# A change to a kernel

A Trainium2 kernel in Tile for eight cores. Each change is traced through the code before it is run; then its result is given, and at the end why.

## The inputs

From the reference program:

~~~python
D_MODEL = 2048
BATCH = 1
SEQ = 256
DEPTH = 1
GRID_W = 64
MEM_LEN = 256
EPS = 1e-6
NA_HEADS = 8
NA_HEAD_DIM = 128
NA_WIDTH = NA_HEADS * NA_HEAD_DIM
NA_ROWS_MAX = 8
NA_COLS = 16
MLA_HEADS = 8
MLA_Q_RANK = 512
MLA_KV_RANK = 256
MLA_NOPE_DIM = 128
MLA_ROPE_DIM = 64
MLA_V_DIM = 128
MLA_QK_DIM = MLA_NOPE_DIM + MLA_ROPE_DIM
MLA_WIDTH = MLA_HEADS * MLA_V_DIM
ROPE_THETA = 10000.0
Q_BLOCK = 128
D_MIX = NA_WIDTH + MLA_WIDTH
IN_WIDTH = 3 * NA_WIDTH + MLA_Q_RANK + MLA_KV_RANK + MLA_ROPE_DIM
X_HEADS = 4
X_HEAD_DIM = D_MODEL // X_HEADS
D_FF = ((8 * D_MODEL + 3 * 256 - 1) // (3 * 256)) * 256
kernel_name = "hybrid_natten_mla_encoder"
_drawn_inputs = setup_float32
def setup_float32(seed: int = 0) -> dict:
    key = jax.random.key(0)
    ks = jax.random.split(key, 24)
    def dense(k, shape, fan_in):
        return jax.random.normal(k, shape, jnp.float32) * (fan_in ** -0.5)
    def gain(k, shape):
        return 1.0 + 0.02 * jax.random.normal(k, shape, jnp.float32)
    L = DEPTH
    return {
        "x": jax.random.normal(ks[0], (BATCH, SEQ, D_MODEL), jnp.float32),
        "mem": jax.random.normal(ks[1], (BATCH, MEM_LEN, D_MODEL), jnp.float32),
        "ln_mix": gain(ks[2], (L, D_MODEL)),
        "w_in": dense(ks[3], (L, D_MODEL, IN_WIDTH), D_MODEL),
        "q_norm": gain(ks[4], (L, MLA_Q_RANK)),
        "kv_norm": gain(ks[5], (L, MLA_KV_RANK)),
        "w_uq": dense(ks[6], (L, MLA_Q_RANK, MLA_HEADS * MLA_QK_DIM), MLA_Q_RANK),
        "w_ukv": dense(ks[7], (L, MLA_KV_RANK, MLA_HEADS * (MLA_NOPE_DIM + MLA_V_DIM)), MLA_KV_RANK),
        "na_rpb": 0.1 * jax.random.normal(ks[8], (L, NA_HEADS, 2 * NA_ROWS_MAX - 1, 2 * NA_COLS - 1), jnp.float32),
        "na_out_norm": gain(ks[9], (L, NA_WIDTH)),
        "mla_out_norm": gain(ks[10], (L, MLA_WIDTH)),
        "w_out": dense(ks[11], (L, D_MIX, D_MODEL), D_MIX),
        "ln_mem": gain(ks[12], (L, D_MODEL)),
        "mem_norm": gain(ks[13], (L, D_MODEL)),
        "w_xq": dense(ks[14], (L, D_MODEL, D_MODEL), D_MODEL),
        "w_xk": dense(ks[15], (L, D_MODEL, D_MODEL), D_MODEL),
        "w_xv": dense(ks[16], (L, D_MODEL, D_MODEL), D_MODEL),
        "w_xo": dense(ks[17], (L, D_MODEL, D_MODEL), D_MODEL),
        "ln_ffn": gain(ks[18], (L, D_MODEL)),
        "w_gate": dense(ks[19], (L, D_MODEL, D_FF), D_MODEL),
        "w_up": dense(ks[20], (L, D_MODEL, D_FF), D_MODEL),
        "w_down": dense(ks[21], (L, D_FF, D_MODEL), D_FF),
        "final_norm": gain(ks[22], (D_MODEL,)),
    }
def setup_float32(seed=0):
    import zlib
    import numpy as np
    out = dict(_drawn_inputs(seed))
    spreads = {}
    factors = {'q_norm': 5.442,
     'kv_norm': 3.457,
     'na_out_norm': 5.333,
     'mla_out_norm': 5.487,
     'ln_mem': 8.0,
     'mem_norm': 8.0,
     'ln_ffn': 5.115,
     'final_norm': 2.828}
    for name, (base, spread) in spreads.items():
        noise = np.random.default_rng([zlib.crc32(name.encode()), seed]).standard_normal(out[name].shape)
        drawn = base * np.exp(spread * noise) if base else spread * noise
        out[name] = __import__('jax').numpy.asarray(drawn.astype(out[name].dtype))
    for name, factor in factors.items():
        out[name] = (out[name] * factor).astype(out[name].dtype)
    return out
def setup_inputs():
    return {k: jnp.asarray(v).astype(jnp.bfloat16) for k, v in setup_float32(0).items()}
~~~

## The kernel

This version passes the check below. Parts that the changes do not touch are left out, as marked.

~~~python
import numpy as np
from concourse import mybir, bass
F16 = mybir.dt.float16
F32 = mybir.dt.float32
BF = mybir.dt.bfloat16
AF = mybir.ActivationFunctionType
OP = mybir.AluOpType
AX = mybir.AxisListType
ALL = ("core_a", "core_b", "hbm")
EPS = 1e-6
def input_shard_spec():
    col = (None, None, ALL)
    return {
        "w_uq": col, "w_ukv": col, "w_out": col,
        "w_xq": col, "w_xk": col, "w_xv": col, "w_xo": col,
        "w_gate": col, "w_up": col, "w_down": (None, ALL, None),
        "na_rpb": (None, ALL, None, None),
        "na_out_norm": (None, ALL), "mla_out_norm": (None, ALL),
        "ln_mem": (None, ALL), "ln_ffn": (None, ALL),
    }
def _tables():
    i = np.arange(128)
# ... lines 23 to 25 left out
    rope = np.concatenate([np.tile(cos, (4, 1)), np.tile(np.concatenate([sin, -sin], 0), (2, 1))], 1)
# ... lines 27 to 31 left out
    R, p = i // 16, i % 16
# ... lines 33 to 36 left out
    J = np.zeros((128, 128), np.float16)
# ... lines 38 to 51 left out
def _pack(d):
    off, o = {}, 0
    for k, v in d.items():
        off[k] = (o, v.shape[1])
        o += v.shape[1]
    return np.concatenate(list(d.values()), 1), off
def kernel(tc, ins, outs):
    nc = tc.nc
    V, A, T, S, Q = nc.vector, nc.scalar, nc.tensor, nc.sync, nc.gpsimd
    rope_np, s8_np, d16 = _tables()
    b16, o16 = _pack(d16)
    t_rope = nc.inline_tensor(rope_np, name="tabrope")
    t_s8 = nc.inline_tensor(s8_np, name="tabsel8")
    t16 = nc.inline_tensor(b16, name="tab16")
    t_id = nc.inline_tensor(np.eye(128, dtype=np.float16), name="tabid")
    G = [list(range(8))]
    W = {k: v[0] for k, v in ins.items() if k != "final_norm"}
    out = outs[0][0]
    SYNC = mybir.DependencyInfo(mybir.DependencyClass.Sync, mybir.DependencyReason.DATA)
    DEPTH = 4
    ET = mybir.EngineType
    ENG = {ET.PE, ET.Activation, ET.DVE, ET.Pool, ET.SP}
    with tc.sbuf_pool(name="perm", bufs=1) as PP, tc.psum_pool(name="ps", bufs=8) as PSP:
        def psum():
            return PSP.tile([128, 512], F32, name="psb", tag="psb")
        cur = [PP]
        def sb(shape, dt, name, tag=None):
            return cur[0].tile(shape, dt, name=name, tag=tag or name)
        c_all = sb([128, 8, 2, 256], F16, "c_all")
        ssc = sb([8, 256], F32, "ssc")
        y_all = [[sb([128, 8, 128], F16, f"y_all{q}{m}") for m in range(2)] for q in range(2)]
        ssy = [[sb([8, 128], F32, f"ssy{q}{m}") for m in range(2)] for q in range(2)]
        u1_all = [sb([128, 8, 2, 128], F16, f"u1_all{q}") for q in range(2)]
        ss1 = [sb([8, 128], F32, f"ss1{q}") for q in range(2)]
        s_all = [sb([128, 256], F32, f"s_all{q}") for q in range(2)]
        o_all = [sb([128, 8, 16, 16], F16, f"o_all{q}") for q in range(2)]
# ... lines 88 to 91 left out
        f_all = [u1_all[q][:].rearrange("p a b c -> p a (b c)").bitcast(BF) for q in range(2)]
        v_all = sb([128, 8, 2, 256], F16, "v_all")
        shared = [c_all, ssc, *y_all[0], *y_all[1], *ssy[0], *ssy[1], *u1_all, *ss1, *s_all, *o_all, *ss2, *x2r, v_all]
        NS = 40
        with tc.collective(replica_groups=G, shared_outs=[t[:] for t in shared], sems=NS) as cc, tc.manual_schedule(engines=ENG):
            sems = list(cc.sems)
            def xch(dst, src, kind, pat):
                sem = sems.pop(0)
                inc = cc.remote_dma_broadcast_einops(dst, src, remote_sem=sem, **{kind: pat})
                cc.wait_inc(sem, inc, acquire=[dst])
            stream = []
            def wload(dst, src):
                d = S.dma_start(out=dst, in_=src)
                if len(stream) >= DEPTH:
                    tc.add_manual_dep(d.ins, stream[-DEPTH].ins.name, SYNC, reason="bounded DMA queue")
                stream.append(d)
            def rows(ap):
                return ap.rearrange("(k p) c -> p k c", p=128)
            def wload_k(tile, src, step):
                v = rows(src)
                n = v.shape[1]
                for k in range(0, n, step):
                    wload(tile[:, k:k + step, :], v[:, k:k + step, :])
            id16 = sb([128, 128], F16, "id16")
            id32 = sb([128, 128], F32, "id32")
            k16 = sb([128, b16.shape[1]], F16, "k16")
            k8 = sb([8, 4, 128], F32, "k8")
            sel32 = sb([128, 2, 128], F32, "sel32")
            def D(n):
                o, w = o16[n]
                return k16[:, o:o + w]
            w_out = sb([128, 16, 256], BF, "w_out")
            w_xq = sb([128, 16, 256], BF, "w_xq")
# ... lines 125 to 131 left out
            kxT = sb([128, 2, 256], F16, "kxT")
            def rsqrt(dst, src, scale=1.0):
                n = dst.shape[0]
                A.activation(dst, src, AF.Ln, bias=epst[0:n, :], scale=scale)
                A.activation(dst, dst, AF.Exp, scale=-0.5)
            def rstd_bcast(parts, sel, name):
                ps = psum()
                n = 0
                for ssd in parts:
                    w = ssd.shape[1]
                    T.matmul(ps[:, n:n + w], k8[:, sel, :], ssd, start=True, stop=True)
                    n += w
                r = sb([128, n], F32, name)
                rsqrt(r[:], ps[:, 0:n])
                return r
            def softmax_a(ps, name, scale=None):
                nm = sb([128, 1], F32, name + "nm")
                p = sb([128, 256], F16, name + "p")
                rs = sb([128, 1], F32, name + "rs")
                V.reduce_max(nm[:], ps[:, 0:256], axis=AX.X, negate=True)
                if scale is None:
                    A.activation(p[:], ps[:, 0:256], AF.Exp, bias=nm[:], accum_out=rs[:])
                else:
                    V.tensor_tensor(nm[:], nm[:], scale, op=OP.mult)
                    A.activation(p[:], ps[:, 0:256], AF.Exp, bias=nm[:], scale=scale, accum_out=rs[:])
                V.reciprocal(rs[:], rs[:])
                dg = sb([128, 128], F16, name + "dg")
                V.tensor_scalar(dg[:], id16[:], rs[:], None, op0=OP.mult)
                return p, dg, name
            def softmax_b(h):
                p, dg, name = h
                pt = psum()
                pT = sb([128, 2, 128], F16, name + "pT")
                for kt in range(2):
                    T.matmul(pt[:, kt * 128:(kt + 1) * 128], p[:, kt * 128:(kt + 1) * 128], dg[:], start=True, stop=True)
                V.tensor_copy(pT[:].rearrange("p a b -> p (a b)"), pt[:, 0:256])
                return pT
            def ssq_a(src, name):
                t = sb(list(src.shape), BF, "sq" + name)
                A.activation(t[:], src, AF.Square)
                return t
            def ssq_b(t, name, dst):
                shp = list(t.shape)
                ps = psum()
                w = shp[-1]
                if len(shp) == 3:
                    for c in range(shp[1]):
                        T.matmul(ps[0:1, 0:w], onesb[:], t[:, c, :], start=(c == 0), stop=(c == shp[1] - 1))
                else:
                    T.matmul(ps[0:1, 0:w], onesb[:], t[:], start=True, stop=True)
                r = sb([1, w], F32, "ssr" + name)
                cp = V.tensor_copy(r[:], ps[0:1, 0:w])
                xch(dst[:], r[:], "repeat", "R p t -> S (R p) t")
                return cp
            with tc.sbuf_pool(name="early", bufs=1) as EP, tc.sbuf_pool(name="early2", bufs=1) as EQ:
                cur[0] = EP
                w_c = EP.tile([128, 16, 128], BF, name="w_c")
                w_qkv = EP.tile([128, 3, 16, 128], BF, name="w_qkv")
                w_uq = EP.tile([128, 4, 192], BF, name="w_uq")
                w_ukv = EP.tile([128, 2, 256], BF, name="w_ukv")
                rope_t = EP.tile([128, 2, 256], F32, name="rope_t")
                brev = EP.tile([128, 2, 256], BF, name="brev")
                x_sb = EP.tile([128, 2, 2048], BF, name="x_sb", tag="xin")
                jk = EP.tile([128, 1024], BF, name="jk")
                grow = EP.tile([16, 128], BF, name="grow")
                grow2 = EP.tile([32, 128], BF, name="grow2")
                warm = jk
                ones32 = EP.tile([128, 128], F32, name="ones32")
                A.dma_start(out=id16[:], in_=t_id[:, :])
                S.dma_start(out=grow[:], in_=W["ln_mix"].rearrange("(k p) -> k p", p=128))
                for q in range(2):
                    for h in range(2):
                        wload(x_sb[:, q, h * 1024:(h + 1) * 1024], W["x"][q * 128:(q + 1) * 128, h * 1024:(h + 1) * 1024])
                A.preload_act_table_set("natural_log_exp_and_others")
                V.memset(warm[:, 0:512], 0.0)
                V.memset(onesb[:], 1.0)
                V.memset(epst[:], EPS)
                V.memset(grow2[:], 1.0)
                V.memset(ones32[:], 1.0)
                def warm_pe(n):
                    ps = psum()
                    for _ in range(n):
                        T.matmul(ps[:], warm[:, 0:128], warm[:, 0:512], start=True, stop=True)
# ... lines 215 to 220 left out
                    v = W[n].rearrange("(k p) -> k p", p=128)
                    Q.dma_start(out=grow2[r0:r0 + v.shape[0], :], in_=v)
                    r0 += v.shape[0]
                Q.dma_start(out=k8[:].rearrange("p a b -> p (a b)"), in_=t_s8[:, :])
                Q.dma_start(out=k16[:], in_=t16[:, :])
                for r in range(4):
                    Q.dma_start(
                        out=brev[(r % 2) * 64:(r % 2) * 64 + 64, r // 2, :].rearrange("p (a b) -> p a b", a=4),
                        in_=bass.AP(ins["na_rpb"], 31 * (7 - r) - 48, [[1, 64], [31, 4], [1, 64]]))
                spid = S.partition_id()
                coff = 3072 + (spid - spid // 7) * 128 - (spid // 6) * 64
                coff = nc.s_assert_within(coff, 3072, 3776, skip_runtime_bounds_check_because="pid is in range(8)")
                wload_k(w_c, W["w_in"][:, bass.ds(coff, 128)], 4)
                wload_k(w_qkv[:, 0], W["w_in"][:, bass.ds(spid * 128, 128)], 4)
                def gains(src, n, dst):
                    ps = psum()
                    T.matmul(ps[:, 0:n], src[:], id16[0:n, 0:n], start=True, stop=True)
                    V.tensor_copy(dst, ps[:, 0:n])
                def transp(src, q, goff, dst, acts, mid=None):
                    for kg in range(4):
                        ps = psum()
                        for k in range(4):
                            T.matmul(ps[:, k * 128:(k + 1) * 128], src[:, q, (kg * 4 + k) * 128:(kg * 4 + k + 1) * 128], id16[:], start=True, stop=True)
                        nv = 4 - acts[kg]
                        if nv:
                            V.tensor_tensor(dst[:, kg * 4:kg * 4 + nv, q * 128:(q + 1) * 128], ps[:, 0:nv * 128].rearrange("p (a b) -> p a b", a=nv),
                                            g32[:, goff + kg * 4:goff + kg * 4 + nv].unsqueeze(2).broadcast_to([128, nv, 128]), op=OP.mult)
                        if mid is not None:
                            mid(kg)
                        for k in range(nv, 4):
                            kk = kg * 4 + k
                            A.activation(dst[:, kk, q * 128:(q + 1) * 128], ps[:, k * 128:(k + 1) * 128], AF.Copy, scale=g32[:, goff + kk:goff + kk + 1])
                class Stats:
                    def __init__(self, src, name):
                        self.src, self.name = src, name
                        self.s4 = sb([128, 2, 2], F32, "s4" + name)
                        self.s2 = sb([128, 2], F32, "s2" + name)
                    def half(self, q, h):
                        A.activation(jk[:], self.src[:, q, h * 1024:(h + 1) * 1024], AF.Square, accum_out=self.s4[:, q, h:h + 1])
                    def finish(self):
                        V.tensor_tensor(self.s2[:], self.s4[:, :, 0], self.s4[:, :, 1], op=OP.add)
                        ds = EP.tile([128, 2, 128], F32, name="ds" + self.name, tag="ds")
                        for q in range(2):
                            V.tensor_scalar(ds[:, q, :], id32[:], self.s2[:, q:q + 1], None, op0=OP.mult)
                        ps = psum()
                        T.matmul(ps[:, 0:256], ones32[:], ds[:].rearrange("p a b -> p (a b)"), start=True, stop=True)
                        self.row = EP.tile([128, 256], F32, name="Rr" + self.name, tag="Rr")
                        rsqrt(self.row[:], ps[:, 0:256], 1.0 / 2048)
                        rsqrt(self.s2[:], self.s2[:], 1.0 / 2048)
                gains(grow, 16, g32[:, 0:16])
                xT = EQ.tile([128, 16, 256], F16, name="xT", tag="xT")
# ... lines 272 to 274 left out
                    if q == 0:
                        V.tensor_copy(id32[:], id16[:])
                gains(grow2, 32, g32[:, 16:48])
                stx.finish()
                gc = sb([128, 1], F32, "gc")
                vpid = V.partition_id()
                V.tensor_copy(gc[:], g32[:, bass.ds(vpid + 32, 1)])
                gna, gmla = g32[:, 40:41], g32[:, 41:42]
                psc = psum()
                for k in range(16):
                    T.matmul(psc[:, 0:256], w_c[:, k, :], xT[:, k, :], start=(k == 0), stop=(k == 15))
                c32 = sb([128, 256], F32, "c32")
                V.tensor_tensor(c32[:], psc[:, 0:256], stx.row[:], op=OP.mult)
                c_snd = sb([128, 2, 256], F16, "c_snd")
                A.activation(c_snd[:, 0, :], c32[:], AF.Copy, scale=gc[:])
# ... lines 290 to 299 left out
                for k in range(8, 16):
                    T.matmul(ps[:, 0:256], w_qkv[:, 0, k, :], xT[:, k, :], start=False, stop=(k == 15))
                V.scalar_tensor_tensor(qT[:], ps[:, 0:256], 128 ** -0.5, stx.row[:], op0=OP.mult, op1=OP.mult)
                msk = sb([128, 2, 256], BF, "msk")
                for q in range(2):
                    Q.tensor_tensor(msk[:, q, :], brev[:, q, :], D("mask"), op=OP.add)
                wload(w_uq[:], rows(W["w_uq"]))
                tc.add_manual_dep(stream[-1].ins, ssr.ins.name, SYNC, reason="send first")
                wload(w_ukv[:], rows(W["w_ukv"]))
                wload(rope_t[:].rearrange("p a b -> p (a b)"), t_rope[:, :])
                for j in (1, 2):
                    wload_k(w_qkv[:, j], W["w_in"][:, bass.ds(spid * 128 + j * 1024, 128)], 4)
                mem_sb = EP.tile([128, 2, 2048], BF, name="mem_sb", tag="xin")
                for q in range(2):
                    for h in range(2):
                        wload(mem_sb[:, q, h * 1024:(h + 1) * 1024], W["mem"][q * 128:(q + 1) * 128, h * 1024:(h + 1) * 1024])
                xo = EP.tile([128, 2, 256], BF, name="xo")
                wload(xo[:], rows(W["x"][:, bass.ds(spid * 256, 256)]))
                wload_k(w_out, W["w_out"], 4)
                w_xk = EQ.tile([128, 16, 256], BF, name="w_xk")
                wload_k(w_xk, W["w_xk"], 4)
                wload_k(w_xq, W["w_xq"], 4)
                w_xv = EQ.tile([128, 16, 256], BF, name="w_xv")
                wload_k(w_xv, W["w_xv"], 4)
                wload_k(w_xo, W["w_xo"], 4)
                for h, n in ((0, "w_gate"), (1, "w_up")):
                    wload_k(wga[:, h], W[n][:, 0:256], 4)
                def attn_out(q, m, pT, vt, g):
                    ps = psum()
                    for kt in range(2):
                        T.matmul(ps[:, 0:128], vt[:, kt, :], pT[:, kt, :], start=(kt == 0), stop=(kt == 1))
                    y = sb([128, 128], F16, f"y{q}{m}")
                    V.tensor_scalar(y[:], ps[:, 0:128], g, None, op0=OP.mult)
                    xch(y_all[q][m][:], y[:], "repeat", "R p t -> S p R t")
                    return ssq_a(ps[:, 0:128], f"y{q}{m}")
                cos, sin = rope_t[:, 0, :], rope_t[:, 1, :]
                def rope(E, src, name):
                    t = sb([128, 256], F32, name + "t")
                    u = sb([128, 256], F32, name + "u")
                    E.tensor_tensor(t[64:128, :], src[64:128, 0:256], cos[64:128, :], op=OP.mult)
                    E.tensor_tensor(u[64:96, :], src[96:128, 0:256], sin[96:128, :], op=OP.mult)
                    E.tensor_tensor(u[96:128, :], src[64:96, 0:256], sin[64:96, :], op=OP.mult)
                    E.tensor_tensor(t[64:128, :], t[64:128, :], u[64:128, :], op=OP.add)
                    return t
# ... lines 344 to 346 left out
                kr = sb([128, 2, 256], F16, "kr")
                Q.tensor_copy(kr[64:128, 0, :], krot[64:128, :])
                Q.tensor_tensor(kr[64:128, 1, :], krot[64:128, :], kr[64:128, 0, :], op=OP.subtract)
                def proj_T(w, k0, nk, c0, cn, p0=0):
                    ps = psum()
                    n = 0
                    for k in range(nk):
                        for h in range(2):
                            T.matmul(ps[p0:p0 + cn, 0:256], w[:, k, c0:c0 + cn], c_all[:, k0 + k, h, :], start=(n == 0), stop=(n == 2 * nk - 1))
                            n += 1
                    return ps
                psr = proj_T(w_uq, 0, 4, 128, 64, 64)
                Rkv = rstd_bcast([ssc[:]], 1, "Rkv")
                ps = psum()
                for kt in range(2):
                    T.matmul(ps[:, kt:kt + 1], ssc[:, kt * 128:(kt + 1) * 128], k8[:, 1, 0:1], start=True, stop=True)
                for kt in range(2):
                    T.matmul(ps[:, 2 + kt:3 + kt], ssc[:, kt * 128:(kt + 1) * 128], k8[:, 0, 0:1], start=True, stop=True)
                RC = sb([128, 4], F32, "RC")
                rsqrt(RC[:], ps[:, 0:4])
                psk = proj_T(w_ukv, 4, 2, 0, 128)
                psq = proj_T(w_uq, 0, 4, 0, 128)
                qrot = rope(V, psr, "qr")
                kn = sb([128, 2, 256], F16, "kn")
                kn32 = sb([128, 256], F32, "kn32", tag="c32")
                qr = sb([128, 2, 256], F16, "qr")
                qn = sb([128, 2, 256], F16, "qn")
                V.tensor_tensor(kn32[:], psk[:, 0:256], Rkv[:], op=OP.mult)
                V.tensor_scalar(RC[:, 2:4], RC[:, 2:4], 192 ** -0.5, None, op0=OP.mult)
                A.activation(qr[64:128, 0, :], qrot[64:128, :], AF.Copy)
                A.activation(kn[:, 0, :], kn32[:], AF.Copy)
                A.activation(qn[:, 0, :], psq[:, 0:256], AF.Copy)
# ... lines 379 to 382 left out
                vm = sb([128, 2, 128], F16, "vm")
                for kt in range(2):
                    n = 0
                    for k in range(2):
                        for h in range(2):
                            T.matmul(ps[:, kt * 128:(kt + 1) * 128], c_all[:, 4 + k, h, kt * 128:(kt + 1) * 128], w_ukv[:, k, 128:256], start=(n == 0), stop=(n == 3))
                            n += 1
                    A.activation(vm[:, kt, :], ps[:, kt * 128:(kt + 1) * 128], AF.Copy, scale=RC[:, kt:kt + 1])
                psm = []
                for q in range(2):
                    ps = psum()
# ... lines 394 to 397 left out
                    for n, (l, r) in enumerate(mm):
                        T.matmul(ps[:, 0:256], l, r, start=(n == 0), stop=(n == len(mm) - 1))
                    psm.append(ps)
                hml = [softmax_a(psm[q], f"ml{q}", RC[:, 2 + q:3 + q]) for q in range(2)]
                ps = psum()
                for k in range(16):
                    T.matmul(ps[:, 0:256], w_qkv[:, 1, k, :], xT[:, k, :], start=(k == 0), stop=(k == 15))
# ... lines 405 to 425 left out
                memT = EQ.tile([128, 16, 256], F16, name="memT", tag="xT")
                stm = Stats(mem_sb, "m")
                for q in range(2):
                    transp(mem_sb, q, 16, memT, (0, 0, 0, 4), lambda kg, q=q: stm.half(q, kg // 2) if kg % 2 == 0 else None)
                    ssq_b(sqna[q], f"y{q}0", ssy[q][0])
                stm.finish()
                pst = psum()
                for ct in range(2):
                    for q in range(2):
# ... lines 435 to 437 left out
                def bc(r):
                    return r.unsqueeze(1).broadcast_to([128, 2, 128])
                def v2(ap):
                    return ap.rearrange("p (a b) -> p a b", a=2)
                x1 = [sb([128, 2, 128], F32, f"x1{q}") for q in range(2)]
                x2 = [sb([128, 2, 128], F32, f"x2{q}") for q in range(2)]
                def send_norm(xt, goff, dst, q, nm):
                    u = sb([128, 2, 128], F16, f"u{nm}{q}")
                    V.tensor_tensor(u[:], xt[:], g32[:, goff:goff + 2].unsqueeze(2).broadcast_to([128, 2, 128]), op=OP.mult)
                    xch(dst[:], u[:], "repeat", "R p c t -> S p R c t")
                    return ssq_a(xt[:], f"{nm}{q}")
                def out_mm(q, m):
                    ps = psum()
                    for ct in range(2):
                        for r in range(8):
                            T.matmul(ps[:, ct * 128:(ct + 1) * 128], w_out[:, m * 8 + r, ct * 128:(ct + 1) * 128],
                                     y_all[q][m][:, r, :], start=(r == 0), stop=(r == 7))
                    return ps
                def xk(dt):
                    ps = psum()
                    for k in range(16):
                        T.matmul(ps[:, 0:256], w_xk[:, k, dt * 128:(dt + 1) * 128], memT[:, k, :], start=(k == 0), stop=(k == 15))
                    V.scalar_tensor_tensor(kxT[:, dt, :], ps[:, 0:256], 512 ** -0.5, stm.row[:], op0=OP.mult, op1=OP.mult)
                vx = sb([128, 2, 256], F16, "vx")
                def xv(kt):
                    ps = psum()
                    for k in range(16):
                        T.matmul(ps[:, 0:256], memT[:, k, kt * 128:(kt + 1) * 128], w_xv[:, k, :], start=(k == 0), stop=(k == 15))
                    A.activation(vx[:, kt, :], ps[:, 0:256], AF.Copy, scale=stm.s2[:, kt:kt + 1])
                t1 = []
                for q in range(2):
# ... lines 469 to 471 left out
                    V.tensor_tensor(t[:], v2(ps[:, 0:256]), bc(Ry[:]), op=OP.mult)
                    V.tensor_tensor(t[:], t[:], xTo[:, :, q * 128:(q + 1) * 128], op=OP.add)
                    t1.append(t)
                for q in range(2):
                    ps = out_mm(q, 0)
                    Ry = rstd_bcast([ssy[q][0][:]], 2, f"Rn{q}")
                    t2 = sb([128, 2, 128], F32, f"t2{q}", tag="t2")
                    V.tensor_tensor(t2[:], v2(ps[:, 0:256]), bc(Ry[:]), op=OP.mult)
                    V.tensor_tensor(x1[q][:], t1[q][:], t2[:], op=OP.add)
                    sq = send_norm(x1[q], 42, u1_all[q], q, "a")
                    xk(q)
                    ssq_b(sq, f"a{q}", ss1[q])
                def xq(q):
                    ps = psum()
                    for dt in range(2):
                        for k in range(16):
                            T.matmul(ps[:, dt * 128:(dt + 1) * 128], w_xq[:, k, dt * 128:(dt + 1) * 128], u1_all[q][:, k // 2, k % 2, :], start=(k == 0), stop=(k == 15))
                    R1 = rstd_bcast([ss1[q][:]], 3, f"R1{q}")
                    qx = sb([128, 2, 128], F16, f"qx{q}")
                    V.tensor_tensor(qx[:], v2(ps[:, 0:256]), bc(R1[:]), op=OP.mult)
                    return qx
                def scores(q, qx):
                    ps = psum()
                    for dt in range(2):
                        T.matmul(ps[:, 0:256], qx[:, dt, :], kxT[:, dt, :], start=(dt == 0), stop=(dt == 1))
                    sx = sb([128, 256], F32, f"sx{q}")
                    A.activation(sx[:], ps[:, 0:256], AF.Copy)
                    xch(s_all[q][:], sx[:], "rearrange", "R (S p) k -> S (R p) k")
                for q in range(2):
                    qx = xq(q)
                    xv(q)
                    scores(q, qx)
                xch(v_all[:], vx[:], "repeat", "R p k c -> S p R k c")
            with tc.sbuf_pool(name="late", bufs=1, reuse_waits="tile") as LP:
                wgb = LP.tile([128, 2, 16, 448], BF, name="wgb")
                w_d = LP.tile([128, 5, 2048], BF, name="w_d")
                w_d5 = LP.tile([128, 2, 512], BF, name="w_d5")
# ... lines 509 to 545 left out
                def gate_up(q):
                    R2 = []
                    def act(gp, up, np, nt, dsts):
                        gs = sb([128, 2, 128], F32, "gs")
                        ex = sb([128, 2, 128], F32, "ex")
                        us = sb([128, 2, 128], F32, "us")
                        g_, e_, u_ = gs[0:np, 0:nt, :], ex[0:np, 0:nt, :], us[0:np, 0:nt, :]
                        rb = R2[0][0:np, :].unsqueeze(1).broadcast_to([np, nt, 128])
                        rbu = rb if up[1] == 0 else R2[0][up[1]:up[1] + np, :].unsqueeze(1).broadcast_to([np, nt, 128])
                        V.tensor_tensor(g_, gp, rb, op=OP.mult)
                        A.activation(e_, g_, AF.Exp, scale=-1.0)
                        V.tensor_tensor(u_, up[0], rbu, op=OP.mult)
                        Q.tensor_tensor(u_, g_, u_, op=OP.mult)
                        A.activation(e_, e_, AF.Copy, bias=1.0)
                        V.reciprocal(e_, e_)
                        for d in dsts:
                            V.tensor_tensor(d, u_, e_, op=OP.mult)
                    def mm(ps, col, w, m0, mw, p0=0):
                        for k in range(16):
                            T.matmul(ps[p0:p0 + mw, col * 128:(col + 1) * 128], w[:, k, m0:m0 + mw], u2_all[q][:, k // 2, k % 2, :], start=(k == 0), stop=(k == 15))
                    def v3(ap):
                        return ap.rearrange("p (a b) -> p a b", b=128)
                    for gi in range(2):
                        ps = psum()
                        w, o = (wga, 0) if gi == 0 else (wgb, 0)
                        for h in range(2):
                            for m in range(2):
                                mm(ps, h * 2 + m, w[:, h], o + m * 128, 128)
                        if gi == 0:
                            R2.append(rstd_bcast([ss2[q][:]], 3, f"R2{q}"))
                        act(v3(ps[:, 0:256]), (v3(ps[:, 256:512]), 0), 128, 2, [aT[q][:, gi * 2:gi * 2 + 2, :]])
                    ps = psum()
                    for h in range(2):
                        mm(ps, h, wgb[:, h], 256, 128)
                    act(v3(ps[:, 0:128]), (v3(ps[:, 128:256]), 0), 128, 1, [aT[q][:, 4:5, :]])
                    ps = psum()
                    for k in range(16):
                        for h in range(2):
                            T.matmul(ps[64 * h:64 * h + 64, 0:128], wgb[:, h, k, 384:448], u2_all[q][:, k // 2, k % 2, :], start=(k == 0), stop=(k == 15))
                    act(v3(ps[0:64, 0:128]), (v3(ps[64:128, 0:128]), 64), 64, 1, [aT[q][0:64, 5:6, :], aT[q][64:128, 5:6, :]])
                def down(q, half):
                    pp = [psum(), psum()]
                    for i in range(2):
                        n = half * 2 + i
                        for f in range(5):
                            T.matmul(pp[i][:], aT[q][:, f, :], w_d[:, f, n * 512:(n + 1) * 512], start=(f == 0), stop=False)
                    for i in range(2):
                        T.matmul(pp[i][:], aT[q][64 * i:64 * i + 64, 5, :], w_d5[64 * i:64 * i + 64, half, :], start=False, stop=True)
                    h0 = half * 1024
                    A.activation(part[q][:, h0:h0 + 512], pp[0][:], AF.Copy)
                    V.tensor_copy(part[q][:, h0 + 512:h0 + 1024], pp[1][:])
                    xch(d_all[q][half], part[q][:, h0:h0 + 1024], "rearrange", "R (S p) n -> S (R p) n")
                def final(q):
                    ps = psum()
                    for hi in range(2):
                        for j in range(4):
                            ch = 2 * j + hi
                            T.matmul(ps[32 * j:32 * j + 32, 0:256], D(f"sel5{hi}"), d_all[q][ch // 4][:, (ch % 4) * 256:(ch % 4 + 1) * 256],
                                     start=(hi == 0), stop=(hi == 1), tile_position=(0, 32 * j))
                    x3 = sb([128, 256], F32, f"x3{q}", tag="x3")
                    V.tensor_tensor(x3[:], ps[:, 0:256], x2r[q][:], op=OP.add)
                    jk3 = sb([128, 256], BF, f"jk3{q}", tag="jk3")
                    ss3 = sb([128, 1], F32, f"ss3{q}")
                    A.activation(jk3[:], x3[:], AF.Square, accum_out=ss3[:])
                    ps = psum()
                    T.matmul(ps[:, 0:1], sel32[:, 1, :], ss3[:], start=True, stop=True)
                    rsqrt(ss3[:], ps[:, 0:1])
                    fo = sb([128, 256], BF, f"fo{q}")
                    V.scalar_tensor_tensor(fo[:], x3[:], ss3[:], gfin[:], op0=OP.mult, op1=OP.mult)
                    xch(f_all[q], fo[:], "repeat", "R p n -> S p R n")
                    ov = out[q * 128:(q + 1) * 128, :].rearrange("(r p) (j n) -> j p r n", r=8, j=8)
                    for j in range(8):
                        (S if j % 2 else A).dma_start(out=ov[j], in_=f_all[q][16 * j:16 * j + 16, :, :])
                gate_up(0)
                for q in range(2):
                    ps = psum()
# ... lines 622 to 627 left out
                down(0, 0)
                down(0, 1)
                down(1, 0)
                final(0)
                down(1, 1)
                final(1)
~~~

## The check

Each version is built for the chip and then run in the instruction-level simulator with its race detector on. The run must end, and the outputs must be finite and agree with the reference within bounds. A version can fail by a data race, a semaphore race, a deadlock, NaN or inf, wrong values, a read of memory that it has not written, or a refusal by the build. The simulator fills memory that was never written with NaN and refuses most reads of bytes that still belong to an earlier tile. Tile gives a tile its slot at its first write; tiles of one tag take their slots in the order in which the code first writes them, while other ready work may be reordered; a deadlock over slots is found when the kernel is built.

## Change 1, to the kernel above

~~~diff
--- before.py
+++ after.py
@@ -192,16 +192,18 @@
                 rope_t = EP.tile([128, 2, 256], F32, name="rope_t")
                 brev = EP.tile([128, 2, 256], BF, name="brev")
                 x_sb = EP.tile([128, 2, 2048], BF, name="x_sb", tag="xin")
-                jk = EP.tile([128, 1024], BF, name="jk")
+                jk = v_all[:].rearrange("p a b c -> p (a b c)").bitcast(BF)[:, 0:1024]
                 grow = EP.tile([16, 128], BF, name="grow")
                 grow2 = EP.tile([32, 128], BF, name="grow2")
-                warm = jk
+                jk2 = v_all[:].rearrange("p a b c -> p (a b c)").bitcast(BF)[:, 1024:2048]
+                warm = jk2
                 ones32 = EP.tile([128, 128], F32, name="ones32")
                 A.dma_start(out=id16[:], in_=t_id[:, :])
-                S.dma_start(out=grow[:], in_=W["ln_mix"].rearrange("(k p) -> k p", p=128))
                 for q in range(2):
                     for h in range(2):
                         wload(x_sb[:, q, h * 1024:(h + 1) * 1024], W["x"][q * 128:(q + 1) * 128, h * 1024:(h + 1) * 1024])
+                        if q + h == 0:
+                            S.dma_start(out=grow[:], in_=W["ln_mix"].rearrange("(k p) -> k p", p=128))
                 A.preload_act_table_set("natural_log_exp_and_others")
                 V.memset(warm[:, 0:512], 0.0)
                 V.memset(onesb[:], 1.0)
@@ -221,17 +223,14 @@
                     v = W[n].rearrange("(k p) -> k p", p=128)
                     Q.dma_start(out=grow2[r0:r0 + v.shape[0], :], in_=v)
                     r0 += v.shape[0]
-                Q.dma_start(out=k8[:].rearrange("p a b -> p (a b)"), in_=t_s8[:, :])
-                Q.dma_start(out=k16[:], in_=t16[:, :])
-                for r in range(4):
-                    Q.dma_start(
-                        out=brev[(r % 2) * 64:(r % 2) * 64 + 64, r // 2, :].rearrange("p (a b) -> p a b", a=4),
-                        in_=bass.AP(ins["na_rpb"], 31 * (7 - r) - 48, [[1, 64], [31, 4], [1, 64]]))
                 spid = S.partition_id()
                 coff = 3072 + (spid - spid // 7) * 128 - (spid // 6) * 64
                 coff = nc.s_assert_within(coff, 3072, 3776, skip_runtime_bounds_check_because="pid is in range(8)")
                 wload_k(w_c, W["w_in"][:, bass.ds(coff, 128)], 4)
+                S.dma_start(out=k8[:].rearrange("p a b -> p (a b)"), in_=t_s8[:, :])
                 wload_k(w_qkv[:, 0], W["w_in"][:, bass.ds(spid * 128, 128)], 4)
+                wload(w_uq[:], rows(W["w_uq"]))
+                wload(w_ukv[:], rows(W["w_ukv"]))
                 def gains(src, n, dst):
                     ps = psum()
                     T.matmul(ps[:, 0:n], src[:], id16[0:n, 0:n], start=True, stop=True)
@@ -255,15 +254,20 @@
                         self.src, self.name = src, name
                         self.s4 = sb([128, 2, 2], F32, "s4" + name)
                         self.s2 = sb([128, 2], F32, "s2" + name)
-                    def half(self, q, h):
-                        A.activation(jk[:], self.src[:, q, h * 1024:(h + 1) * 1024], AF.Square, accum_out=self.s4[:, q, h:h + 1])
+                    def half(self, q, h, dve=False):
+                        v = self.src[:, q, h * 1024:(h + 1) * 1024]
+                        if dve:
+                            V.scalar_tensor_tensor(jk2, v, 1.0, v, op0=OP.mult, op1=OP.mult, accum_out=self.s4[:, q, h:h + 1])
+                        else:
+                            A.activation(jk, v, AF.Square, accum_out=self.s4[:, q, h:h + 1])
+                    def sums(self):
+                        V.tensor_tensor(self.s2[:], self.s4[:, :, 0], self.s4[:, :, 1], op=OP.add)
+                        self.ds = EP.tile([128, 2, 128], F32, name="ds" + self.name, tag="ds")
+                        for q in range(2):
+                            V.tensor_scalar(self.ds[:, q, :], id32[:], self.s2[:, q:q + 1], None, op0=OP.mult)
                     def finish(self):
-                        V.tensor_tensor(self.s2[:], self.s4[:, :, 0], self.s4[:, :, 1], op=OP.add)
-                        ds = EP.tile([128, 2, 128], F32, name="ds" + self.name, tag="ds")
-                        for q in range(2):
-                            V.tensor_scalar(ds[:, q, :], id32[:], self.s2[:, q:q + 1], None, op0=OP.mult)
                         ps = psum()
-                        T.matmul(ps[:, 0:256], ones32[:], ds[:].rearrange("p a b -> p (a b)"), start=True, stop=True)
+                        T.matmul(ps[:, 0:256], ones32[:], self.ds[:].rearrange("p a b -> p (a b)"), start=True, stop=True)
                         self.row = EP.tile([128, 256], F32, name="Rr" + self.name, tag="Rr")
                         rsqrt(self.row[:], ps[:, 0:256], 1.0 / 2048)
                         rsqrt(self.s2[:], self.s2[:], 1.0 / 2048)
@@ -275,14 +279,17 @@
                     if q == 0:
                         V.tensor_copy(id32[:], id16[:])
                 gains(grow2, 32, g32[:, 16:48])
-                stx.finish()
+                stx.sums()
                 gc = sb([128, 1], F32, "gc")
                 vpid = V.partition_id()
                 V.tensor_copy(gc[:], g32[:, bass.ds(vpid + 32, 1)])
                 gna, gmla = g32[:, 40:41], g32[:, 41:42]
+                warm_pe(5)
                 psc = psum()
                 for k in range(16):
                     T.matmul(psc[:, 0:256], w_c[:, k, :], xT[:, k, :], start=(k == 0), stop=(k == 15))
+                    if k == 11:
+                        stx.finish()
                 c32 = sb([128, 256], F32, "c32")
                 V.tensor_tensor(c32[:], psc[:, 0:256], stx.row[:], op=OP.mult)
                 c_snd = sb([128, 2, 256], F16, "c_snd")
@@ -300,15 +307,16 @@
                 for k in range(8, 16):
                     T.matmul(ps[:, 0:256], w_qkv[:, 0, k, :], xT[:, k, :], start=False, stop=(k == 15))
                 V.scalar_tensor_tensor(qT[:], ps[:, 0:256], 128 ** -0.5, stx.row[:], op0=OP.mult, op1=OP.mult)
-                msk = sb([128, 2, 256], BF, "msk")
-                for q in range(2):
-                    Q.tensor_tensor(msk[:, q, :], brev[:, q, :], D("mask"), op=OP.add)
-                wload(w_uq[:], rows(W["w_uq"]))
+                wload(rope_t[:].rearrange("p a b -> p (a b)"), t_rope[:, :])
                 tc.add_manual_dep(stream[-1].ins, ssr.ins.name, SYNC, reason="send first")
-                wload(w_ukv[:], rows(W["w_ukv"]))
-                wload(rope_t[:].rearrange("p a b -> p (a b)"), t_rope[:, :])
                 for j in (1, 2):
                     wload_k(w_qkv[:, j], W["w_in"][:, bass.ds(spid * 128 + j * 1024, 128)], 4)
+                    if j == 1:
+                        S.dma_start(out=k16[:], in_=t16[:, :])
+                        for r in range(4):
+                            S.dma_start(
+                                out=brev[(r % 2) * 64:(r % 2) * 64 + 64, r // 2, :].rearrange("p (a b) -> p a b", a=4),
+                                in_=bass.AP(ins["na_rpb"], 31 * (7 - r) - 48, [[1, 64], [31, 4], [1, 64]]))
                 mem_sb = EP.tile([128, 2, 2048], BF, name="mem_sb", tag="xin")
                 for q in range(2):
                     for h in range(2):
@@ -318,9 +326,9 @@
                 wload_k(w_out, W["w_out"], 4)
                 w_xk = EQ.tile([128, 16, 256], BF, name="w_xk")
                 wload_k(w_xk, W["w_xk"], 4)
-                wload_k(w_xq, W["w_xq"], 4)
                 w_xv = EQ.tile([128, 16, 256], BF, name="w_xv")
                 wload_k(w_xv, W["w_xv"], 4)
+                wload_k(w_xq, W["w_xq"], 4)
                 wload_k(w_xo, W["w_xo"], 4)
                 for h, n in ((0, "w_gate"), (1, "w_up")):
                     wload_k(wga[:, h], W[n][:, 0:256], 4)
@@ -347,6 +355,9 @@
                 kr = sb([128, 2, 256], F16, "kr")
                 Q.tensor_copy(kr[64:128, 0, :], krot[64:128, :])
                 Q.tensor_tensor(kr[64:128, 1, :], krot[64:128, :], kr[64:128, 0, :], op=OP.subtract)
+                msk = sb([128, 2, 256], BF, "msk")
+                for q in range(2):
+                    Q.tensor_tensor(msk[:, q, :], brev[:, q, :], D("mask"), op=OP.add)
                 def proj_T(w, k0, nk, c0, cn, p0=0):
                     ps = psum()
                     n = 0
@@ -359,11 +370,9 @@
                 Rkv = rstd_bcast([ssc[:]], 1, "Rkv")
                 ps = psum()
                 for kt in range(2):
-                    T.matmul(ps[:, kt:kt + 1], ssc[:, kt * 128:(kt + 1) * 128], k8[:, 1, 0:1], start=True, stop=True)
-                for kt in range(2):
-                    T.matmul(ps[:, 2 + kt:3 + kt], ssc[:, kt * 128:(kt + 1) * 128], k8[:, 0, 0:1], start=True, stop=True)
-                RC = sb([128, 4], F32, "RC")
-                rsqrt(RC[:], ps[:, 0:4])
+                    T.matmul(ps[:, 2 * kt:2 * kt + 2], ssc[:, kt * 128:(kt + 1) * 128], k8[:, 0:2, 0], start=True, stop=True)
+                RC = sb([128, 2, 2], F32, "RC")
+                rsqrt(RC[:].rearrange("p a b -> p (a b)"), ps[:, 0:4])
                 psk = proj_T(w_ukv, 4, 2, 0, 128)
                 psq = proj_T(w_uq, 0, 4, 0, 128)
                 qrot = rope(V, psr, "qr")
@@ -372,7 +381,7 @@
                 qr = sb([128, 2, 256], F16, "qr")
                 qn = sb([128, 2, 256], F16, "qn")
                 V.tensor_tensor(kn32[:], psk[:, 0:256], Rkv[:], op=OP.mult)
-                V.tensor_scalar(RC[:, 2:4], RC[:, 2:4], 192 ** -0.5, None, op0=OP.mult)
+                V.tensor_scalar(RC[:, :, 0], RC[:, :, 0], 192 ** -0.5, None, op0=OP.mult)
                 A.activation(qr[64:128, 0, :], qrot[64:128, :], AF.Copy)
                 A.activation(kn[:, 0, :], kn32[:], AF.Copy)
                 A.activation(qn[:, 0, :], psq[:, 0:256], AF.Copy)
@@ -387,7 +396,7 @@
                         for h in range(2):
                             T.matmul(ps[:, kt * 128:(kt + 1) * 128], c_all[:, 4 + k, h, kt * 128:(kt + 1) * 128], w_ukv[:, k, 128:256], start=(n == 0), stop=(n == 3))
                             n += 1
-                    A.activation(vm[:, kt, :], ps[:, kt * 128:(kt + 1) * 128], AF.Copy, scale=RC[:, kt:kt + 1])
+                    A.activation(vm[:, kt, :], ps[:, kt * 128:(kt + 1) * 128], AF.Copy, scale=RC[:, kt, 1:2])
                 psm = []
                 for q in range(2):
                     ps = psum()
@@ -398,7 +407,7 @@
                     for n, (l, r) in enumerate(mm):
                         T.matmul(ps[:, 0:256], l, r, start=(n == 0), stop=(n == len(mm) - 1))
                     psm.append(ps)
-                hml = [softmax_a(psm[q], f"ml{q}", RC[:, 2 + q:3 + q]) for q in range(2)]
+                hml = [softmax_a(psm[q], f"ml{q}", RC[:, q, 0:1]) for q in range(2)]
                 ps = psum()
                 for k in range(16):
                     T.matmul(ps[:, 0:256], w_qkv[:, 1, k, :], xT[:, k, :], start=(k == 0), stop=(k == 15))
@@ -426,9 +435,12 @@
                 memT = EQ.tile([128, 16, 256], F16, name="memT", tag="xT")
                 stm = Stats(mem_sb, "m")
                 for q in range(2):
-                    transp(mem_sb, q, 16, memT, (0, 0, 0, 4), lambda kg, q=q: stm.half(q, kg // 2) if kg % 2 == 0 else None)
+                    transp(mem_sb, q, 16, memT, (0, 0, 2, 4))
                     ssq_b(sqna[q], f"y{q}0", ssy[q][0])
-                stm.finish()
+                for q in range(2):
+                    stm.half(q, 0)
+                    stm.half(q, 1, True)
+                stm.sums()
                 pst = psum()
                 for ct in range(2):
                     for q in range(2):
@@ -472,15 +484,22 @@
                     V.tensor_tensor(t[:], v2(ps[:, 0:256]), bc(Ry[:]), op=OP.mult)
                     V.tensor_tensor(t[:], t[:], xTo[:, :, q * 128:(q + 1) * 128], op=OP.add)
                     t1.append(t)
+                stm.finish()
+                sqa = []
                 for q in range(2):
                     ps = out_mm(q, 0)
                     Ry = rstd_bcast([ssy[q][0][:]], 2, f"Rn{q}")
                     t2 = sb([128, 2, 128], F32, f"t2{q}", tag="t2")
                     V.tensor_tensor(t2[:], v2(ps[:, 0:256]), bc(Ry[:]), op=OP.mult)
                     V.tensor_tensor(x1[q][:], t1[q][:], t2[:], op=OP.add)
-                    sq = send_norm(x1[q], 42, u1_all[q], q, "a")
-                    xk(q)
-                    ssq_b(sq, f"a{q}", ss1[q])
+                    sqa.append(send_norm(x1[q], 42, u1_all[q], q, "a"))
+                    if q == 1:
+                        xk(0)
+                    ssq_b(sqa[q], f"a{q}", ss1[q])
+                xk(1)
+                for q in range(2):
+                    xv(q)
+                xch(v_all[:], vx[:], "repeat", "R p k c -> S p R k c")
                 def xq(q):
                     ps = psum()
                     for dt in range(2):
@@ -499,9 +518,7 @@
                     xch(s_all[q][:], sx[:], "rearrange", "R (S p) k -> S (R p) k")
                 for q in range(2):
                     qx = xq(q)
-                    xv(q)
                     scores(q, qx)
-                xch(v_all[:], vx[:], "repeat", "R p k c -> S p R k c")
             with tc.sbuf_pool(name="late", bufs=1, reuse_waits="tile") as LP:
                 wgb = LP.tile([128, 2, 16, 448], BF, name="wgb")
                 w_d = LP.tile([128, 5, 2048], BF, name="w_d")
@@ -583,19 +600,30 @@
                         for h in range(2):
                             T.matmul(ps[64 * h:64 * h + 64, 0:128], wgb[:, h, k, 384:448], u2_all[q][:, k // 2, k % 2, :], start=(k == 0), stop=(k == 15))
                     act(v3(ps[0:64, 0:128]), (v3(ps[64:128, 0:128]), 64), 64, 1, [aT[q][0:64, 5:6, :], aT[q][64:128, 5:6, :]])
-                def down(q, half):
+                def down(q, half, mid=None):
                     pp = [psum(), psum()]
+                    last = q == 1 and half == 1
+                    h0 = half * 1024
                     for i in range(2):
                         n = half * 2 + i
                         for f in range(5):
                             T.matmul(pp[i][:], aT[q][:, f, :], w_d[:, f, n * 512:(n + 1) * 512], start=(f == 0), stop=False)
-                    for i in range(2):
-                        T.matmul(pp[i][:], aT[q][64 * i:64 * i + 64, 5, :], w_d5[64 * i:64 * i + 64, half, :], start=False, stop=True)
-                    h0 = half * 1024
-                    A.activation(part[q][:, h0:h0 + 512], pp[0][:], AF.Copy)
-                    V.tensor_copy(part[q][:, h0 + 512:h0 + 1024], pp[1][:])
+                        if last:
+                            T.matmul(pp[i][:], aT[q][64 * i:64 * i + 64, 5, :], w_d5[64 * i:64 * i + 64, half, :], start=False, stop=True)
+                            if i == 0:
+                                A.activation(part[q][:, h0:h0 + 512], pp[0][:], AF.Copy)
+                                if mid is not None:
+                                    mid()
+                    if last:
+                        V.tensor_copy(part[q][:, h0 + 512:h0 + 768], pp[1][:, 0:256])
+                        A.activation(part[q][:, h0 + 768:h0 + 1024], pp[1][:, 256:512], AF.Copy)
+                    else:
+                        for i in range(2):
+                            T.matmul(pp[i][:], aT[q][64 * i:64 * i + 64, 5, :], w_d5[64 * i:64 * i + 64, half, :], start=False, stop=True)
+                        A.activation(part[q][:, h0:h0 + 512], pp[0][:], AF.Copy)
+                        V.tensor_copy(part[q][:, h0 + 512:h0 + 1024], pp[1][:])
                     xch(d_all[q][half], part[q][:, h0:h0 + 1024], "rearrange", "R (S p) n -> S (R p) n")
-                def final(q):
+                def final_a(q):
                     ps = psum()
                     for hi in range(2):
                         for j in range(4):
@@ -606,7 +634,10 @@
                     V.tensor_tensor(x3[:], ps[:, 0:256], x2r[q][:], op=OP.add)
                     jk3 = sb([128, 256], BF, f"jk3{q}", tag="jk3")
                     ss3 = sb([128, 1], F32, f"ss3{q}")
-                    A.activation(jk3[:], x3[:], AF.Square, accum_out=ss3[:])
+                    V.scalar_tensor_tensor(jk3[:], x3[:], 1.0, x3[:], op0=OP.mult, op1=OP.mult, accum_out=ss3[:])
+                    return x3, ss3
+                def final_b(q, h):
+                    x3, ss3 = h
                     ps = psum()
                     T.matmul(ps[:, 0:1], sel32[:, 1, :], ss3[:], start=True, stop=True)
                     rsqrt(ss3[:], ps[:, 0:1])
@@ -615,7 +646,7 @@
                     xch(f_all[q], fo[:], "repeat", "R p n -> S p R n")
                     ov = out[q * 128:(q + 1) * 128, :].rearrange("(r p) (j n) -> j p r n", r=8, j=8)
                     for j in range(8):
-                        (S if j % 2 else A).dma_start(out=ov[j], in_=f_all[q][16 * j:16 * j + 16, :, :])
+                        (A if q == 1 and j % 2 else S).dma_start(out=ov[j], in_=f_all[q][16 * j:16 * j + 16, :, :])
                 gate_up(0)
                 for q in range(2):
                     ps = psum()
@@ -628,6 +659,7 @@
                 down(0, 0)
                 down(0, 1)
                 down(1, 0)
-                final(0)
-                down(1, 1)
-                final(1)
+                h0 = final_a(0)
+                down(1, 1, lambda: final_b(0, h0))
+                h1 = final_a(1)
+                final_b(1, h1)
~~~

### Trace

1. The hunks, in diff order.
   - `jk` and `warm` become bf16 views of `v_all`: elements 0:1024 and 1024:2048. The `grow` load moves after the first x piece.
   - Pool loads of `k8`, `k16`, `brev` move to the S queue. `w_uq` and `w_ukv` load earlier.
   - `Stats.half` gains a VectorE form writing `jk2`. `finish` splits into `sums` and `finish`.
   - `warm_pe(5)` precedes `psc`; `stx.finish()` runs at k == 11.
   - `rope_t` takes the "send first" edge. `k16` and `brev` load after j == 1. `w_xv` loads before `w_xq`. `msk` moves after `kr`.
   - `RC` becomes `[128, 2, 2]`, with new indices.
   - The memory statistics run after both `transp` passes; `stm.finish()` follows t1.
   - `xk` is reordered; `xv` and the `v_all` broadcast move ahead of `xq`.
   - `down` gets `mid` and a split last evacuation; `final` splits in two; output queues change.

2. View sizes. `v_all` is `[128, 8, 2, 256]` F16, 4096 two-byte elements per partition, so 0:1024 and 1024:2048 are inside and disjoint. `warm[:, 0:512]` is zeroed by `V.memset` before `warm_pe`. The early statistics are called through the unchanged `half(q, h)` form as far as printed (lines 272 to 274 are left out), which writes `jk`. `warm_pe(5)` then reads zeros, and its PSUM result is never read. These uses hold locally.

3. Moved loads. `k8` is first read in `rstd_bcast`, after the c exchange, and its S load is traced before `gains`. `k16` is loaded in the j loop; the printed reader `D("mask")` comes later, after `kr`. Lines 290 to 299 are left out and sit before that load, so a reader there cannot be excluded. `brev` for r = 0 starts at 31*7-48 = 169 and ends at 169+63+93+63 = 388, inside 15*31 = 465. Source and target are both bf16, which matters because the Trainium skill's DMA page reserves casts for SWDGE. `w_uq` and `w_ukv` now need no send first. `rope_t` waits on `ssr`, whose inputs come from loads already ahead on S. No cycle appears.

4. Statistics and PSUM. `psc` accumulates in one tile while `stx.finish()` takes another; two live tiles do not share a bank, so that `start=True` cannot clear `psc`'s bits. `stx.row` is written before `c32` reads it. For `stm`, the single slot of `ds` is rewritten by `stm.sums()` after `stx.finish()` has read it. The `Rr` slot is rewritten by `stm.finish()`, after the printed `stx.row` readers. `xk` and `xv` come after `stm.finish()`, so `stm.row` and `stm.s2` are written first. All four `s4` columns are written: h = 0 by ACT, h = 1 by VectorE.

5. `RC`. For kt = 0, `k8[:, 0:2, 0]` gives two columns to `ps[:, 0:2]`; kt = 1 gives `ps[:, 2:4]`. Selector 0 fed the old columns 2:4 and selector 1 the old 0:2. Now `RC[:, kt, 0]` is the query factor and `RC[:, kt, 1]` the kv factor, matching `RC[:, q, 0:1]` in softmax and `RC[:, kt, 1:2]` for `vm`. Each matmul is a closed group on its own columns, and PSUM clearing touches bits, not data. The values agree.

6. VectorE squares. `V.scalar_tensor_tensor(jk2, v, 1.0, v, ...)` reads two SBUF inputs with the same start partition, so the quadrant hazard of the VectorE page does not arise. `accum_out` is F32 in both places. That it sums is taken from its counterpart on ACT; the Trainium skill does not say so for this call.

7. Tail. In `down(1, 1)` pass i = 0 closes `pp[0]`, ACT copies it, and `mid` runs `final_b(0, h0)`; pass i = 1 then fills `pp[1]`. VectorE copies columns 0:256 and ACT 256:512 of that bank; Tile serializes two engines on one bank. The part columns 512:768 and 768:1024 are covered before the exchange. `down(1, 1)` with its `mid` takes three PSUM tiles. No fault is found.

8. `v_all` across cores. It stands in `shared`, so every peer writes it by `xch(v_all[:], vx[:], "repeat", "R p k c -> S p R k c")`. Could a fast core X land its share in a slow core P while P still writes `jk` or `jk2` for `mem_sb`? On P, Tile's dependencies order P's own broadcast after P's scratch writes, but X's write into P needs a chain of messages, direct or through another core, that P starts after those writes and X consumes before its send.

9. P's side. The loop sends `ssy[q][0]` through `ssq_b(sqna[q], ...)` for q = 0, then 1. Only after it come `stm.half(q, 0)` and `stm.half(q, 1, True)`, the last writers of the scratch. P's next printed send is `u1_all[0]` in `send_norm`, ordered after `stm.sums()` by VectorE's queue, then `ss1[0]`.

10. X's side. `vx` needs `memT`, `w_xv` and `stm.s2`, all local. The PE queue ahead of `xv` contains `out_mm(q, 0)` and `rstd_bcast([ssy[q][0][:]], ...)`, consuming P's messages up to `ssy[1][0]`, then `xk(0)`, the matmul for `ss1`, and `xk(1)`. None reads `u1_all` or `ss1`; their readers are in `xq`, now after the `v_all` broadcast. The latest consumed P message is thus `ssy[1][0]`, sent before P's halves.

11. Location of X's remaining wait. `cc.wait_inc(sem, inc, acquire=[dst])` for `u1_all` and `ss1` is written before the `v_all` send. If it blocked the same queue that issues the broadcast, X would wait for P's `u1_all` and `ss1` and the order would exist. The printed call names the acquired destination and no engine. Ready signals issued per broadcast would also order it; the printed code shows only the collective's entry. Before the change the send followed `xq(1)` and the scratch was a private tile, so neither mattered. The added distance, `out_mm` plus 64 matmuls, is time and not order.

12. Weighing. Arithmetic, loads, slots and the tail close on the printed lines, apart from the noted unseen ones. The unclosed place is the scratch in `v_all`: P's `stm.half` writes against X's earlier broadcast, with no consumed message between them unless the wait or ready mechanism supplies one. On the printed data dependencies the forecast is a data race between a remote write to `v_all` and local square scratch; a blocking wait on the issuing queue is the main way it would instead pass.

Verdict before the run: it fails with a data race (chance of passing: 45 in 100).

### Result

The version failed with a data race.

~~~text
concourse.bass_interp.WorkerRaceCondition: Worker process crashed during simulation: 1 (exit code 1), 2 (exit code 1), 3 (exit code 1), 4 (exit code 1), 5 (exit code 1), 6 (exit code 1), 7 (exit code 1), 8 (exit code 1)
Worker 1 raised bass_rust.RaceCondition: Multi-core race on v_all_122: prior op issued by core 0, current op issued by core 1 (detected on core 0)
WRITE(v_all_122) without proper synchronization with prior op WRITE(v_all_122) which is core 0 Activation instruction #48, but this WRITE is only synchronized with core 0 Activation instructions through #34.
Prior Instruction I-718 : ACT Activation wait:S[Activation_88]>=46 out=[dt.bfloat16@v_all_122_set:[[4096, 128], [1, 1024]], dt.float32@s4m_644_set+2:[[4, 128], [1, 1]]] in=[dt.bfloat16@mem_sb_351_set+2048:[[4096, 128], [1, 1024]], 0, 1, 0] func=ActivationFunctionType.Square  update:S[Activation_88]++1 layer=timed_kernel
Current Instruction I-940 :  PL RemoteDMABroadcastHostgenTriggerAnt wait:S[Activation_88]>=63 out=[dt.float16@v_all_122_set:[[4096, 128], [1, 4096]]] in=[dt.float16@vx_734_set:[[512, 128], [1, 512]]] contiguous_bytes=1024 remote_sem=115 remote_sem_name=collective_14_88 local_sem_update=SyncUpdate(sync_type='semaphore', id=164, ant_name='DMAHOSTGEN3_88', update_mode='sem-add-imm', update_value=16, update_reg=None) src_stride_d=0 src_stride_i=262144 src_stride_j=0 dst_stride_s=1024 dst_stride_i=262144 dst_stride_j=0 dim_i=128 dim_j=1 dst_shared=False cce=0 cce_dtype=0 replica_group_size=8 port_p [cut]
Prior Instruction Traceback:
File "kernel.py", line 441, in kernel
stm.half(q, 0)
File "kernel.py", line 262, in half
A.activation(jk, v, AF.Square, accum_out=self.s4[:, q, h:h + 1])
Current Instruction Traceback:
File "kernel.py", line 502, in tile_own_7791463e0
~~~

## Trying a fix

Steps 8 to 11 found it: core 1's `v_all` broadcast, I-940, reaches core 0 while `stm.half(q, 0)` there, I-718 with q = 1, is Activation #48, ordered only through #34. The `jk2` squares share the fault, so both memory scratches need core-private bytes.

~~~diff
--- before.py
+++ after.py
@@ -435,4 +435,6 @@
                 memT = EQ.tile([128, 16, 256], F16, name="memT", tag="xT")
                 stm = Stats(mem_sb, "m")
+                w_cf = w_c[:].rearrange("p a b -> p (a b)")
+                jk, jk2 = w_cf[:, 0:1024], w_cf[:, 1024:2048]
                 for q in range(2):
                     transp(mem_sb, q, 16, memT, (0, 0, 2, 4))
~~~

`half` looks up the rebound names, so memory squares fill the two halves of `w_c`, 2048 bf16 elements, which no peer writes and whose printed readers end with `psc`. Earlier scratch uses in `v_all` precede messages that peers consume. No space is added. A left-out later reader of `w_c` or a second race in the reordered tail remains possible, but neither looks likely. Chance of passing: 82 in 100.

The patched version passed the check.

The run confirms that rebinding both names to halves of `w_c` cures the fault; the patched version was not run on a chip. Peers never write there, and the early `v_all` push stays. "need core-private bytes" is too strong: a push made dependent on `xq` would also order the write. The forecast guessed at left-out lines for other uses of `w_c`, and its sentence on the earlier scratch uses rests on left-out lines too. The patch gives up only the earlier release of `w_c`; the early squares and `warm` stay in `v_all`.

## Why change 1 failed

The rule, borne out by the message, is that a remote write needs a dependency chain from the local write. Before the change the scratch was `jk`, a private tile, so the place of the push did not matter to it. The `wait_inc` calls ahead of the push give no such chain: they execute nothing; later accesses of the acquired buffer wait, and the push is none of these.

On a chip no late landing is shown, though a late square would overwrite received values (not run).

The trace in hindsight. The forecast was right, and steps 8 to 10, which decided it, hold. Recounted: 388 for `brev`, 64 matmuls in the two `xk` and two `xv`, four `s4` columns. Step 3 overlooks that `id16`, which `ssr` needs through `xT`, is loaded on ACT's queue and not on S, and step 7 counts its part columns from `h0`. Step 11 left open whether `wait_inc` blocks the issuing queue or a ready signal orders the send; the result settles both against it. Steps 2, 3 and 9 rest partly on left-out lines, and step 6 guessed that VectorE's `accum_out` sums; the patched version keeps that call and passed.

To carry over. When scratch is placed in a buffer that peers push into, find a chain of messages, direct or through another core, that each sender consumes before its push and that this core can start only after its last use of the scratch, reads included. Recheck that chain when the push is moved earlier or a scratch use later; by default a `wait_inc` written between executes nothing and does not by itself hold a push that accesses none of its acquired buffer.
